# A change to a kernel

A Trainium2 kernel in Tile. Each change is traced through the code before it is run; then its result is given, and at the end why.

## The inputs

From the reference program:

~~~python
D_MODEL = 1024
BATCH = 1
SEQ = 1024
DEPTH = 1
CHUNK = 64
Q_BLOCK = 128
FOX_HEADS = 8
FOX_HEAD_DIM = 64
FOX_WIDTH = FOX_HEADS * FOX_HEAD_DIM
DIFF_HEADS = 4
DIFF_HEAD_DIM = 64
DIFF_V_DIM = 2 * DIFF_HEAD_DIM
DIFF_WIDTH = DIFF_HEADS * DIFF_V_DIM
N_BRANCH = 2
IN_COLS = 3 * FOX_WIDTH + FOX_HEADS + 3 * DIFF_WIDTH + N_BRANCH * D_MODEL
N_GROUPS = 4
EXPERTS_PER_GROUP = 8
N_EXPERTS = N_GROUPS * EXPERTS_PER_GROUP
TOP_K_EXPERT = 2
D_EXPERT = D_MODEL // 2
MOE_BLOCK = 128
EPS = 1e-6
kernel_name = "fox_diffattn_hiermoe_hybrid_block"
_drawn_inputs = setup_inputs
def setup_inputs(seed: int = 0) -> dict:
    key = jax.random.key(seed)
    ks = jax.random.split(key, 24)
    n = jax.random.normal
    f = jnp.float32
    L = DEPTH
    return {
        "x": n(ks[0], (BATCH, SEQ, D_MODEL), f),
        "g_mix": 1.0 + 0.01 * n(ks[1], (L, D_MODEL), f),
        "w_in": n(ks[2], (L, D_MODEL, IN_COLS), f) * D_MODEL ** -0.5,
        "b_fgate": 1.0 + 0.5 * n(ks[3], (L, FOX_HEADS), f),
        "b_gate": 0.1 * n(ks[4], (L, N_BRANCH * D_MODEL), f),
        "lam_q1": 0.1 * n(ks[5], (L, DIFF_HEAD_DIM), f),
        "lam_k1": 0.1 * n(ks[6], (L, DIFF_HEAD_DIM), f),
        "lam_q2": 0.1 * n(ks[7], (L, DIFF_HEAD_DIM), f),
        "lam_k2": 0.1 * n(ks[8], (L, DIFF_HEAD_DIM), f),
        "g_subln": 1.0 + 0.01 * n(ks[9], (L, DIFF_V_DIM), f),
        "w_pa": n(ks[10], (L, FOX_WIDTH, D_MODEL), f) * FOX_WIDTH ** -0.5,
        "w_pb": n(ks[11], (L, DIFF_WIDTH, D_MODEL), f) * DIFF_WIDTH ** -0.5,
        "w_o": n(ks[12], (L, D_MODEL, D_MODEL), f) * D_MODEL ** -0.5,
        "g_moe": 1.0 + 0.01 * n(ks[13], (L, D_MODEL), f),
        "w_group": n(ks[14], (L, D_MODEL, N_GROUPS), f) * D_MODEL ** -0.5,
        "b_group": 0.01 * n(ks[15], (L, N_GROUPS), f),
        "w_expert": n(ks[16], (L, D_MODEL, N_EXPERTS), f) * D_MODEL ** -0.5,
        "b_expert": 0.01 * n(ks[17], (L, N_GROUPS, EXPERTS_PER_GROUP), f),
        "w1": n(ks[18], (L, N_EXPERTS, D_MODEL, D_EXPERT), f) * D_MODEL ** -0.5,
        "w3": n(ks[19], (L, N_EXPERTS, D_MODEL, D_EXPERT), f) * D_MODEL ** -0.5,
        "w2": n(ks[20], (L, N_EXPERTS, D_EXPERT, D_MODEL), f) * D_EXPERT ** -0.5,
        "g_final": 1.0 + 0.01 * n(ks[21], (D_MODEL,), f),
    }
def setup_inputs(seed=0):
    import zlib
    import numpy as np
    out = dict(_drawn_inputs(seed))
    spreads = {}
    factors = {'g_mix': 2.918,
     'lam_q1': 8.0,
     'g_subln': 4.982,
     'g_moe': 2.984,
     'b_group': 8.0,
     'b_expert': 5.699,
     'g_final': 5.491}
    for name, (base, spread) in spreads.items():
        noise = np.random.default_rng([zlib.crc32(name.encode()), seed]).standard_normal(out[name].shape)
        drawn = base * np.exp(spread * noise) if base else spread * noise
        out[name] = __import__('jax').numpy.asarray(drawn.astype(out[name].dtype))
    for name, factor in factors.items():
        out[name] = (out[name] * factor).astype(out[name].dtype)
    return out
~~~

## The kernel

This version passes the check below. Parts that the changes do not touch are left out, as marked.

~~~python
import math
from contextlib import ExitStack
import concourse.bass as bass
import concourse.tile as tile
from concourse import mybir
from concourse._compat import with_exitstack
F32 = mybir.dt.float32
F32R = mybir.dt.float32r
BF16 = mybir.dt.bfloat16
I32 = mybir.dt.int32
AF = mybir.ActivationFunctionType
OP = mybir.AluOpType
AX = mybir.AxisListType
PSUM = bass.MemoryType.PSUM
S = 1024
D = 1024
NT = S // 128
KC = D // 128
FOX_H = 8
DIFF_H = 4
N_EXP = 32
# ... lines 22 to 29 left out
CAP = 96
# ... lines 31 to 35 left out
def split(nc, hi, lo, src, scale=None):
# ... lines 37 to 39 left out
    else:
        nc.scalar.activation(hi, src, AF.Copy, scale=scale)
        nc.vector.scalar_tensor_tensor(lo, src, scale, f32(hi), op0=OP.mult, op1=OP.subtract)
class Block:
    def __init__(self, ctx, tc, a):
        self.ctx, self.tc, self.nc, self.a = ctx, tc, tc.nc, a
    def pool(self, st, name, bufs=1, **kw):
        return st.enter_context(self.tc.tile_pool(name=name, bufs=bufs, reuse_waits="tile", **kw))
# ... lines 48 to 63 left out
    def constants_late(self):
# ... lines 65 to 69 left out
        nc.vector.tensor_scalar(self.cmask, jp, 0.0, NEG, op0=OP.is_gt, op1=OP.mult)
        self.before = c.tile([128, 128], BF16, name="before")
        nc.vector.tensor_scalar(self.before, jp, 0.0, None, op0=OP.is_gt)
# ... lines 73 to 81 left out
        nc.vector.tensor_scalar(self.bgate, self.bgate, 0.5, None, op0=OP.mult)
        nc.vector.tensor_scalar(self.gsub, self.gsub, 1.0 - LAM_INIT, None, op0=OP.mult)
        self.nlam = c.tile([128, 1], F32, name="nlam")
        with ExitStack() as st:
# ... lines 86 to 90 left out
            for i in range(2):
                nc.vector.scalar_tensor_tensor(lt[:, 2 * i], lt[:, 2 * i], 1.0, lt[:, 2 * i + 1],
                                               op0=OP.mult, op1=OP.mult, accum_out=ls[:, i:i + 1])
# ... lines 94 to 100 left out
    def rstd(self, pool, ss, n, tag, q=128):
        nc = self.nc
        m = pool.tile([q, 1], F32, name=tag + "m")
        nc.vector.tensor_scalar(m, ss, 1.0 / n, EPS, op0=OP.mult, op1=OP.add)
# ... lines 105 to 107 left out
    def stage_z1(self):
        nc, a = self.nc, self.a
        self.vscr_f = self.dram("vscr_f", [S, FOX_H, 128], F32)
        self.vscr_d = self.dram("vscr_d", [S, DIFF_H, 256], F32)
        self.ffall = self.cst.tile([128, NT, FOX_H], F32, name="ffall")
        with ExitStack() as st:
# ... lines 114 to 117 left out
            gm = gp.tile([128, D], F32, name="gm")
            W, X = {}, {}
            def load_x(t):
                X[t] = xp.tile([128, D], F32, name="xt", bufs=4)
                nc.sync.dma_start(X[t], a["x"][0, t * 128:(t + 1) * 128])
# ... lines 123 to 138 left out
            def norm(t):
                xt = X.pop(t)
                h = xp.tile([128, D], F32, name="h")
                ss = xp.tile([128, 1], F32, name="ss")
                nc.scalar.activation(h, xt, AF.Square, accum_out=ss)
                r = self.rstd(xp, ss, D, "r1")
                nc.vector.scalar_tensor_tensor(h, xt, r, gm, op0=OP.mult, op1=OP.mult)
# ... lines 146 to 191 left out
    def stage_forget(self, p, pp):
        nc = self.nc
        self.fscr = self.dram("fscr", [FOX_H, S], F32)
# ... lines 195 to 212 left out
        t1 = p.tile([8, S], F32, name="t1")
        for hb in range(2):
# ... lines 215 to 222 left out
            nc.vector.scalar_tensor_tensor(t1[:, c], ps[0:8], -1.0, t1[:, c], op0=OP.mult, op1=OP.subtract)
        nc.sync.dma_start(self.fscr, t1)
        yield
    def z2_setup(self, st):
        self.qscr_f = self.dram("qscr_f", [FOX_H, 128, S], F32)
        self.kscr_f = self.dram("kscr_f", [FOX_H, 128, S], F32)
        self.qscr_d = self.dram("qscr_d", [2 * DIFF_H, 128, S], F32)
        self.kscr_d = self.dram("kscr_d", [2 * DIFF_H, 128, S], F32)
        self.gscr = self.dram("gscr", [2 * D, S], F32)
        p = self.pool(st, "ht", side="right")
        self.hT = [p.tile([128, KC, S], F32R, name=f"ht{i}") for i in range(2)]
# ... lines 234 to 246 left out
    def z2_pieces(self, chunks):
        ahead = self.z2_weights(chunks[0][0])
        for i, c in enumerate(chunks):
            w = ahead
            for m in self.z2_chunk(*c, *w):
                yield
                if m == KC and i + 1 < len(chunks):
                    ahead = self.z2_weights(chunks[i + 1][0])
    def fill(self, n):
        self.owed += n
        while self.owed >= 1:
            self.owed -= 1
            next(self.pieces_z2, None)
    def z2_chunk(self, c0, kind, scr, j, hi, lo):
        nc = self.nc
        m = 0
        for hb in range(2):
# ... lines 264 to 276 left out
            else:
                sl = self.szp.tile([128, 512], F32, name="sl")
                split(nc, sh.bitcast(F32R), sl.bitcast(F32R), ps, 0.125 if kind == "q" else None)
                for i in range(2):
                    nc.sync.dma_start(scr[j + i, 0:64, tk], sh[64 * i:64 * i + 64])
                    nc.sync.dma_start(scr[j + i, 64:128, tk], sl[64 * i:64 * i + 64])
# ... lines 283 to 290 left out
    def att_setup(self, st):
        nc = self.nc
        self.oscr = [self.dram(f"oscr{s}", [D, S], F32) for s in range(2)]
# ... lines 294 to 304 left out
    def scores(self, Q, Qx, K, i, bias, mask):
# ... lines 306 to 308 left out
        t = self.tp.tile([128, S], F32, name="te")
        nm = None
        for c0 in range(0, n, 512):
# ... lines 312 to 320 left out
            nc.vector.tensor_tensor_reduce(out=t[:, c0:c0 + v], in0=ps[:, :v], in1=bias[:, c0:c0 + v], scale=-1.0,
                                           scalar=3.0e38 if nm is None else nm, op0=OP.add, op1=OP.min, accum_out=m)
# ... lines 323 to 340 left out
    def load_k(self, ks, h, hb):
        n = (hb + 1) * 512
        k = self.kp.tile([128, S], F32R, name="kk")
# ... lines 344 to 362 left out
    def pipeline(self, steps):
        prev = due = None
        self.late = []
        for fill, step in steps:
# ... lines 367 to 372 left out
            if prev:
                prev[0]()
# ... lines 375 to 377 left out
                due = prev[1]
            prev = scores
        prev[0]()
        for product in (due, prev[1]):
# ... lines 382 to 386 left out
    def fox_steps(self, h):
        nc = self.nc
        s = {}
        def step(i, fill):
            hb, n = i // 4, (i + 1) * 128
            if i == 0:
                s["K"] = self.load_k(self.kscr_f, h, 1)
                s["nF"] = self.bp.tile([128, S], F32, name="nF")
# ... lines 395 to 405 left out
            nc.vector.tensor_scalar(e[:, :n], e[:, :n], rs, None, op0=OP.mult)
# ... lines 407 to 410 left out
            def product():
                PT, V, q = s.pop(("PT", i - 1)), s["V"], slice(i % 4 * 128 - 128, i % 4 * 128 + 128)
# ... lines 413 to 423 left out
    def diff_bias(self):
        nc = self.nc
        self.bscr = self.dram("bscr", [DIFF_H, 128, S], F32)
        with ExitStack() as st:
            p = self.pool(st, "db")
            di = p.tile([128, S], I32, name="di")
            nc.gpsimd.iota(di, pattern=[[1, S]], base=-(S - 128), channel_multiplier=-1)
            dist = p.tile([128, S], F32, name="dist")
            nc.vector.tensor_copy(dist, di)
            nc.scalar.activation(dist, dist, AF.Abs)
            nc.vector.memset(dist[0:64, S - 64:], -NEG)
            b = p.tile([128, S], F32, name="db")
            for h in range(DIFF_H):
                nc.vector.tensor_scalar(b, dist, -(2.0 ** (-8.0 / DIFF_H * (h + 1))), None, op0=OP.mult)
                nc.sync.dma_start(self.bscr[h], b)
    def diff_steps(self, h):
        nc = self.nc
        s = {}
        def step(i, fill):
            hb, n = i // 4, (i + 1) * 128
            if i == 0:
                s["K"] = [self.load_k(self.kscr_d, 2 * h + c, 1) for c in range(2)]
                s["bias"] = self.bp.tile([128, S], F32, name="nF")
# ... lines 447 to 450 left out
            if i == 0:
                s["V"] = []
                for p in range(2):
# ... lines 454 to 456 left out
                    s["V"].append(v)
            po, rsum = s[hb]
            e1, r1 = self.scores(*s["Q"][0], s["K"][0], i, s["bias"][:, S - n:], False)
            fill(0.3)
            e2, r2 = self.scores(*s["Q"][1], s["K"][1], i, s["bias"][:, S - n:], False)
            cf = self.sp.tile([128, 1], F32, name="cf")
            nc.vector.reciprocal(cf, r2)
            nc.vector.scalar_tensor_tensor(cf, cf, self.nlam, r1, op0=OP.mult, op1=OP.mult)
            nc.vector.tensor_scalar(rsum[:, i % 4:i % 4 + 1], r1, r1, EPS, op0=OP.mult, op1=OP.mult)
            nc.vector.scalar_tensor_tensor(e1[:, :n], e2[:, :n], cf, e1[:, :n], op0=OP.mult, op1=OP.add)
# ... lines 467 to 470 left out
            def product():
                PT, V, q = s.pop(("PT", i - 1)), s["V"], slice(i % 4 * 128 - 128, i % 4 * 128 + 128)
# ... lines 473 to 480 left out
    def diff_norm(self, h, hb, po, rsum):
# ... lines 482 to 487 left out
        def factors():
# ... lines 489 to 491 left out
            ms = self.sp.tile([128, 4], F32, name="ms")
            nc.vector.scalar_tensor_tensor(ms, pr[:, 0:4], 1.0 / 128, rsum, op0=OP.mult, op1=OP.add)
            rc = self.sp.tile([128, 4], F32, name="rc")
            nc.gpsimd.tensor_tensor(rc, ms, self.mhalf[:, 0:4], op=OP.pow)
            rb.append(rc)
# ... lines 497 to 511 left out
    def proj_setup(self, sa, sb, sw):
        nc, a = self.nc, self.a
        self.x2 = self.dram("x2", [S, D], F32)
        self.h2 = self.dram("h2", [S, D], F32)
        self.ys = self.dram("ys", [2 * S, D], F32)
        self.rpsum = self.pool(sb, "ppt", 1, space=PSUM)
        self.ptb = self.rpsum.tile([CAP, 2 * N_EXP], F32, name="ptb")
# ... lines 519 to 524 left out
        self.gmoe = cp.tile([128, D], F32, name="gmoe")
        nc.sync.dma_start(self.gmoe, self.bcast(a["g_moe"]))
        wr = self.wroute = cp.tile([128, KC, N_GRP + N_EXP], F32, name="wr")
# ... lines 528 to 530 left out
        for nh in range(2):
            wop = self.pool((sb, sw)[nh], f"wo{nh}", 1, side="right")
            self.wo.append([wop.tile([128, KC, 512], F32R, name=f"wo{s}") for s in range(2)])
# ... lines 534 to 536 left out
        nc.vector.tensor_tensor(wr, wr, gcol.unsqueeze(2).to_broadcast([128, KC, N_GRP + N_EXP]), op=OP.mult)
        br = self.broute = cp.tile([128, N_GRP + N_EXP], F32, name="br")
# ... lines 539 to 564 left out
    def branches(self, hb):
# ... lines 566 to 572 left out
        Y = self.Y = [self.yp.tile([128, KC, 512], F32R, name=f"y{s}") for s in range(2)]
        for j in range(KC):
            hi, lo = self.bw.pop(j, None) or self.branch_weights(j)
            g = self.tpp.tile([128, 2, 512], F32, name="g")
            for b in range(2):
                nc.sync.dma_start(g[:, b], self.gscr[b * D + j * 128:b * D + (j + 1) * 128, tk])
            for b in range(2):
# ... lines 580 to 584 left out
                nc.vector.scalar_tensor_tensor(g[:, b], g[:, b], 1.0, ps, op0=OP.add, op1=OP.mult)
            nc.vector.tensor_add(g[:, 0], g[:, 0], g[:, 1])
            split(nc, Y[0][:, j], Y[1][:, j], g[:, 0], 0.5)
            if hb == 0:
                self.load_wo(j)
    def out_proj(self, t, nh, xt, before):
        nc, a = self.nc, self.a
        Y, wo = self.Y, self.wo[1 - nh]
# ... lines 593 to 595 left out
        for k in range(KC):
            if before and k in (3, 6):
                next(before, None)
            nc.tensor.matmul(ps, Y[0][:, k, q], wo[0][:, k], start=(k == 0), stop=False)
            nc.tensor.matmul(ps, Y[0][:, k, q], wo[1][:, k], start=False, stop=False)
            nc.tensor.matmul(ps, Y[1][:, k, q], wo[0][:, k], start=False, stop=(k == KC - 1))
        nc.vector.tensor_add(xt[:, n], ps, xt[:, n])
    def tile_norm(self, t, xt):
# ... lines 604 to 611 left out
        yield
        h = self.xpp.tile([128, D], F32, name="h2t")
        ss = self.xpp.tile([128, 1], F32, name="ss2")
        nc.vector.tensor_tensor_reduce(out=h, in0=xt, in1=xt, scale=1.0, scalar=0.0, op0=OP.mult, op1=OP.add, accum_out=ss)
        r = self.rstd(self.xpp, ss, D, "r2")
        pl = self.rpsum.tile([128, N_GRP + N_EXP], F32, name="pl")
        for k in range(KC):
            nc.tensor.matmul(pl, hT[:, k], self.wroute[:, k], start=(k == 0), stop=(k == KC - 1))
        lg = self.xpp.tile([128, N_GRP + N_EXP], F32, name="lg")
        nc.vector.scalar_tensor_tensor(lg, pl, r, self.broute, op0=OP.mult, op1=OP.add)
        nc.sync.dma_start(self.x2[rows], xt)
        with self.tc.issue_after(self.pow.ins):
            nc.gpsimd.tensor_tensor(h.rearrange("q (k p) -> q p k", k=KC), xt.rearrange("q (p k) -> q p k", k=KC),
                                    self.gmoe.rearrange("q (p k) -> q p k", k=KC), op=OP.mult)
        nc.scalar.activation(h, h, AF.Copy, scale=r)
        nc.sync.dma_start(self.h2[rows], h)
        if t < NT // 2:
            for i in range(4):
                self.ys_clear(4 * t + i)
        routed = self.route_tile(t, lg)
        yield
        self.place_tile(t, *routed)
    def route_setup(self):
        nc = self.nc
        p = self.rp = self.pool(self.ctx, "route")
        self.tbl_o = self.dram("tbl_o", [CAP * N_OVF, 2], F32)
        fill = p.tile([CAP, 2 * N_OVF], F32, name="fill")
        nc.vector.memset(fill, 0.0)
        nc.sync.dma_start(self.tbl_o.rearrange("(s e) c -> s (e c)", e=N_OVF), fill)
        self.io32 = p.tile([128, 32], F32, name="io32")
        nc.gpsimd.iota(self.io32, pattern=[[1, 32]], base=0, channel_multiplier=0, allow_small_or_imprecise_dtypes=True)
        self.rev32 = p.tile([128, 32], F32, name="rev32")
        nc.vector.tensor_scalar(self.rev32, self.io32, -1.0, 1000.0, op0=OP.mult, op1=OP.add)
        self.tok2 = p.tile([128, NT, 2], F32, name="tok2")
        nc.gpsimd.iota(self.tok2, pattern=[[128, NT], [S, 2]], base=0, channel_multiplier=1,
                       allow_small_or_imprecise_dtypes=True)
        self.yroom = p.tile([128, D], F32, name="ylast")
        self.ylast = self.yroom[:CAP]
        nc.gpsimd.memset(self.yroom, 0.0)
        self.pos = p.tile([128, NT, 2], F32, name="pos")
        self.eid = p.tile([128, NT, 2], F32, name="eid")
        self.rec = p.tile([128, NT, 2, 2], F32, name="rec")
        self.prev = p.tile([128, NT + 1, 32], BF16, name="prev")
        nc.vector.memset(self.prev[:, 0], 0.0)
        nc.vector.tensor_scalar(self.tok2, self.tok2, -PAD_ID, None, op0=OP.add)
        self.scattered = []
    def first_of(self, p, x, mx, n, tag):
        nc = self.nc
        c = p.tile([128, 32], F32, name=tag + "c")
        nc.vector.scalar_tensor_tensor(c[:, :n], x, mx, self.rev32[:, :n], op0=OP.is_equal, op1=OP.mult)
        mi = p.tile([128, 1], F32, name=tag + "i")
        nc.vector.reduce_max(mi, c[:, :n], axis=AX.X)
        return c[:, :n], mi
    def route_tile(self, t, lg):
        nc, p = self.nc, self.rwork
        gl, el = lg[:, 0:4], lg[:, 4:36]
        gm = p.tile([128, 1], F32, name="gm")
        nc.vector.reduce_max(gm, gl, axis=AX.X)
        gc, gi = self.first_of(p, gl, gm, 4, "g")
        pen = p.tile([128, 4], F32, name="pen")
        nc.vector.tensor_scalar(pen, gc, gi, NEG, op0=OP.not_equal, op1=OP.mult)
        em = p.tile([128, 4, 8], F32, name="em")
        nc.vector.tensor_tensor(em, el.rearrange("p (g e) -> p g e", g=4),
                                pen.unsqueeze(2).to_broadcast([128, 4, 8]), op=OP.add)
        x = em.rearrange("p g e -> p (g e)")
        v, oh, ix = [], [], []
        for k in range(2):
            mx = p.tile([128, 1], F32, name=f"v{k}")
            nc.vector.reduce_max(mx, x, axis=AX.X)
            c, mi = self.first_of(p, x, mx, 32, f"e{k}")
            o = p.tile([128, 32], F32, name=f"oh{k}")
            nc.vector.tensor_scalar(o, c, mi, None, op0=OP.is_equal)
            v.append(mx)
            oh.append(o)
            ix.append(mi)
            if k == 0:
                x2 = p.tile([128, 32], F32, name="em2")
                nc.vector.scalar_tensor_tensor(x2, o, NEG, x, op0=OP.mult, op1=OP.add)
# ... lines 690 to 701 stand in the diff
        gs = p.tile([128, 1], F32, name="gs")
        nc.scalar.activation(ge, gl, AF.Exp, bias=ngm, accum_out=gs)
        nv = p.tile([128, 1], F32, name="nv")
        nc.vector.tensor_scalar(nv, v[0], -1.0, None, op0=OP.mult)
        e2 = p.tile([128, 1], F32, name="e2")
        nc.scalar.activation(e2, v[1], AF.Exp, bias=nv)
        den = p.tile([128, 1], F32, name="den")
# ... lines 709 to 720 stand in the diff
        pp = self.rpsum.tile([128, 32], F32, name="pp")
        nc.tensor.matmul(pp, self.onesb, self.prev[:, t], start=True, stop=False)
        nc.tensor.matmul(pp, self.before, sel, start=False, stop=True)
        for k in range(2):
            j = p.tile([128, 32], F32, name="junk")
            nc.vector.scalar_tensor_tensor(j, pp, 1.0, oh[k], op0=OP.mult, op1=OP.mult,
                                           accum_out=self.pos[:, t, k:k + 1])
        for k in range(2):
            os = p.tile([128, CAP], F32, name="os")
            nc.vector.tensor_scalar(os, self.jcol[:, :CAP], self.pos[:, t, k:k + 1], None, op0=OP.is_equal)
            nc.tensor.matmul(self.ptb, os, rv[k].rearrange("p e c -> p (e c)"), start=(t == 0 and k == 0),
                             stop=(t == NT - 1 and k == 1))
    def tiles(self, order, after=None):
        steps, fresh, X = iter(()), False, {}
        firsts = [o for o in order if o[1] == 0]
        for t, nh in order:
            if nh == 0:
                X[t] = self.x2p.tile([128, D], F32, name="x2t") if t < NT // 2 else self.fx[t]
                self.nc.sync.dma_start(X[t], self.a["x"][0, t * 128:(t + 1) * 128])
            self.out_proj(t, nh, X[t], steps if fresh else None)
            fresh = False
            if after and (t, nh) == firsts[-1]:
                after()
            if nh == 1:
                for _ in steps:
                    pass
                steps, fresh = self.tile_norm(t, X[t]), True
        for _ in steps:
            pass
    def scatter_rows(self, tbl, idx, t, n):
        for k in range(2):
            d = self.nc.gpsimd.indirect_dma_start(
                out=tbl, out_offset=bass.IndirectOffsetOnAxis(ap=idx[:, k:k + 1], axis=0),
                in_=self.rec[:, t, k], in_offset=None, bounds_check=n - 1, oob_is_err=False)
            for o in self.scattered:
                self.tc.declare_no_dep(d.ins, o.ins, reason="no two tokens share a slot")
            self.scattered.append(d)
    def slots(self):
        nc, p = self.nc, self.rp
        tb = self.ptb.rearrange("s (e c) -> s e c", c=2)
        fi = self.rwork.tile([CAP, N_EXP], F32, name="sf")
        nc.vector.tensor_scalar(fi, tb[:, :, 0], float(S) - PAD_ID, -float(S), op0=OP.is_ge, op1=OP.mult)
        self.gi = p.tile([CAP, N_EXP], I32, name="sg")
        nc.vector.scalar_tensor_tensor(self.gi, tb[:, :, 0], PAD_ID, fi, op0=OP.add, op1=OP.add)
        self.yi = p.tile([CAP, N_EXP], I32, name="sy")
        nc.vector.tensor_scalar(self.yi, tb[:, :, 0], PAD_ID, None, op0=OP.add)
        self.wt = p.tile([CAP, N_EXP], F32, name="sw")
        self.slots_done = nc.vector.tensor_copy(self.wt, tb[:, :, 1])
    def overflow_slots(self, p, pp):
        nc = self.nc
        ps = pp.tile([128, 32], F32, name="mpt")
        nc.tensor.matmul(ps, self.onesb, self.prev[:, NT], start=True, stop=True)
        M = (S - 1) // CAP
        thr = p.tile([128, M], F32, name="othr")
        nc.gpsimd.iota(thr, pattern=[[CAP, M]], base=CAP, channel_multiplier=0, allow_small_or_imprecise_dtypes=True)
        bno = p.tile([1, N_OVF], F32, name="obno")
        nc.gpsimd.iota(bno, pattern=[[1, N_OVF]], base=0, channel_multiplier=0, allow_small_or_imprecise_dtypes=True)
        cnt = p.tile([128, 32], F32, name="cnt")
        nc.vector.tensor_copy(cnt, ps)
        wk = self.yroom[:, :672]
        gt = wk[:, :32 * M].rearrange("p (e m) -> p e m", m=M)
        nc.vector.tensor_tensor(gt, cnt.unsqueeze(2).to_broadcast([128, 32, M]),
                                thr.unsqueeze(1).to_broadcast([128, 32, M]), op=OP.is_gt)
        sums = []
        for i in range(2):
            sums.append(p.tile([128, 48], F32, name=f"osum{i}"))
            nc.gpsimd.memset(sums[i][:, :16], 0.0)
        nb = p.tile([128, 32], F32, name="nb")
        nc.vector.reduce_sum(nb, gt, axis=AX.X)
        nc.vector.tensor_copy(sums[0][:, 16:], nb)
        for i, d in enumerate((1, 2, 4, 8, 16)):
            a, b = sums[i % 2], sums[1 - i % 2]
            nc.vector.tensor_add(b[:, 16:], a[:, 16:], a[:, 16 - d:48 - d])
        inc = sums[1][:, 16:]
        ob = p.tile([128, 32], F32, name="ob")
        nc.vector.tensor_sub(ob, inc, nb)
        bl = p.tile([1, N_OVF + 1], F32, name="bl")
        le = wk[0:1].rearrange("p (b e) -> p b e", e=32)
        nc.vector.tensor_tensor(le, inc[0:1].unsqueeze(1).to_broadcast([1, N_OVF, 32]),
                                bno.unsqueeze(2).to_broadcast([1, N_OVF, 32]), op=OP.is_le)
        nc.vector.reduce_sum(bl[:, :N_OVF], le, axis=AX.X)
        nc.vector.tensor_scalar(bl[:, :N_OVF], bl[:, :N_OVF], float(N_EXP - 1), None, op0=OP.min)
# ... lines 803 to 805 left out
        pos, eid = [x.rearrange("p t k -> p (t k)") for x in (self.pos, self.eid)]
        oh = wk[:, :512].rearrange("p (t e) -> p t e", e=32)
        nc.vector.tensor_tensor(oh, self.io32.unsqueeze(1).to_broadcast([128, 2 * NT, 32]),
                                eid.unsqueeze(2).to_broadcast([128, 2 * NT, 32]), op=OP.is_equal)
        nc.vector.tensor_tensor(oh, oh, ob.unsqueeze(1).to_broadcast([128, 2 * NT, 32]), op=OP.mult)
        oo = p.tile([128, 2 * NT], F32, name="oo_")
        nc.vector.reduce_sum(oo, oh, axis=AX.X)
        po = p.tile([128, 2 * NT], F32, name="po_")
        nc.vector.tensor_scalar(po, pos, -float(CAP), float(N_OVF), op0=OP.add, op1=OP.mult)
# ... lines 815 to 818 left out
        nc.vector.reduce_sum(gs, ge, axis=AX.X)
        nc.vector.scalar_tensor_tensor(po, gs, 1.0 - float(CAP * N_OVF), po, op0=OP.mult, op1=OP.add)
        nc.vector.tensor_add(oo, oo, po)
        big = p.tile([128, 2 * NT], F32, name="big")
        nc.vector.tensor_scalar(big, pos, float(CAP), 1.0e6, op0=OP.is_lt, op1=OP.mult)
# ... lines 824 to 831 left out
    def slot(self, keep=False):
        p, i = self.free.pop(0)
        if not keep:
            self.free.append((p, i))
        return p.tile([128, 2 * D], F32, name=f"mraw{i}")
    def add_slots(self, st, n):
        p = self.pool(st, "mwr")
        self.free = [(p, i) for i in range(n)] + self.free
    def expert_piece(self, e, i):
        wi, s = divmod(i, 2)
        shape = [128, 4, D_EXP] if wi < 2 else [128, 2, D]
        raw = self.slot().rearrange("p (k n) -> p k n", k=shape[1])
        src = self.a[("w1", "w3", "w2")[wi]][0, ORDER[e] if isinstance(e, int) else e].rearrange("(p c) n -> p c n", p=128)
        d = self.nc.sync.dma_start(raw, src[:, s * shape[1]:(s + 1) * shape[1]])
        if len(self.loads) >= 3:
            self.tc.add_manual_dep(d.ins, self.loads[-3].ins.name, mybir.DependencyInfo(
                mybir.DependencyClass.Sync, mybir.DependencyReason.DATA), reason="few loads in flight")
        self.loads.append(d)
        return raw, shape
    def expert_split(self, raw, shape):
        nc = self.nc
        out = []
        for c in range(2):
            h = shape[1] // 2
            src = raw[:, c * h:(c + 1) * h]
            hi = self.wh.tile([128, D], F32R, name="mhi").rearrange("p (k n) -> p k n", k=h)
            lo = self.wh.tile([128, D], F32R, name="mlo").rearrange("p (k n) -> p k n", k=h)
            split(nc, hi, lo, src)
            out += [(hi[:, j], lo[:, j]) for j in range(h)]
        return out
    def expert_gather(self, X, gi):
        self.nc.gpsimd.indirect_dma_start(out=X, out_offset=None, in_=self.h2,
                                          in_offset=bass.IndirectOffsetOnAxis(ap=gi, axis=0),
                                          bounds_check=S - 1, oob_is_err=False)
    def expert_x(self, X):
        nc = self.nc
        XT = [self.xp.tile([128, KC, CAP], F32R, name=f"XT{s}") for s in range(2)]
        for k in range(0, KC, 4):
            pt = self.pt.tile([128, 4, CAP], F32, name="mpt")
            for j in range(4):
                nc.tensor.transpose(pt[:, j], X[:, (k + j) * 128:(k + j + 1) * 128], self.ident[:CAP, :CAP])
            split(nc, XT[0][:, k:k + 4], XT[1][:, k:k + 4], pt)
        return XT
    def expert_up(self, XT, w, m=0, mid=None):
        nc = self.nc
        ps = self.pab.tile([CAP, D_EXP], F32, name=f"m{m}", bufs=2 - m)
        for k in range(KC):
            if mid and k == 6:
                mid()
            hi, lo = w[k // 4][k % 4]
            nc.tensor.matmul(ps, XT[0][:, k], hi, start=(k == 0), stop=False)
            nc.tensor.matmul(ps, XT[0][:, k], lo, start=False, stop=False)
            nc.tensor.matmul(ps, XT[1][:, k], hi, start=False, stop=(k == KC - 1))
        return ps
    def expert_gated(self, a, b):
        nc = self.nc
        g = self.xp.tile([CAP, D_EXP], F32, name="mg", bufs=1)
        gp = g.rearrange("c (k p) -> c p k", k=4)
        nc.scalar.activation(gp, a.rearrange("c (p k) -> c p k", k=4), AF.Silu)
        self.last_mul = nc.vector.tensor_mul(gp, b.rearrange("c (p k) -> c p k", k=4), gp)
        return g
    def expert_g(self, g):
        nc = self.nc
        GT = [self.xp.tile([128, 4, CAP], F32R, name=f"GT{s}", bufs=1) for s in range(2)]
        pt = self.pt.tile([128, 4, CAP], F32, name="mpt")
        for j in range(4):
            nc.tensor.transpose(pt[:, j], g[:, j * 128:(j + 1) * 128], self.ident[:CAP, :CAP])
        split(nc, GT[0], GT[1], pt)
        return GT
    def expert_down(self, GT, w, wt, xs=None):
        nc = self.nc
        y = None if xs is not None else self.xp.tile([CAP, D], F32, name="my", bufs=1)
        ps = [self.py.tile([CAP, 512], F32, name="mpy") for _ in range(2)]
        for k in range(4):
            hi, lo = w[k // 2][k % 2]
            for n in range(2):
                nn = slice(n * 512, (n + 1) * 512)
                nc.tensor.matmul(ps[n], GT[0][:, k], hi[:, nn], start=(k == 0), stop=False)
                nc.tensor.matmul(ps[n], GT[0][:, k], lo[:, nn], start=False, stop=False)
                nc.tensor.matmul(ps[n], GT[1][:, k], hi[:, nn], start=False, stop=(k == 3))
        for n in range(2):
            nn = slice(n * 512, (n + 1) * 512)
            if xs is not None:
                nc.vector.scalar_tensor_tensor(xs[:, nn], ps[n], wt, xs[:, nn], op0=OP.mult, op1=OP.add)
            else:
                nc.scalar.activation(y[:, nn], ps[n], AF.Copy, scale=wt)
        self.down_ps = ps
        return y
    def scatter_y(self, y, yi):
        self.nc.gpsimd.indirect_dma_start(out=self.ys, out_offset=bass.IndirectOffsetOnAxis(ap=yi, axis=0),
                                          in_=y, in_offset=None, bounds_check=2 * S - 1, oob_is_err=False)
    def moe_pools(self, st, deep):
        self.xp = self.pool(st, "mx", 2 if deep else 1)
        self.wh = self.pool(st, "mwh", 8 if deep else 12)
        self.pt = self.pool(st, "mpt", 3, space=PSUM)
# ... lines 927 to 939 stand in the diff
        nc, a = self.nc, self.a
        XB = 2
        p = self.pool(st, "moe")
        X = [p.tile([CAP, D], F32, name=f"X{i}") for i in range(XB)]
        for i in range(XB):
            nc.gpsimd.memset(X[i], 0.0)
# ... lines 946 to 981 stand in the diff
                XT[e + 2] = self.expert_x(X[e % XB])
                if e + 3 < N_EXP:
                    self.expert_gather(X[(e + 1) % XB], gi[e + 3])
# ... lines 985 to 1000 stand in the diff
        nc.vector.scalar_tensor_tensor(sl[:, D:], sl[:, :D], r, self.gfin[:CAP], op0=OP.mult, op1=OP.mult)
        nc.gpsimd.indirect_dma_start(out=a["out"][0], out_offset=bass.IndirectOffsetOnAxis(ap=gi[-1], axis=0),
                                     in_=sl[:, D:], in_offset=None, bounds_check=S - 1, oob_is_err=False)
        for n in range(2):
            nc.scalar.activation(self.ylast[:, n * 512:(n + 1) * 512], self.down_ps[n], AF.Copy, scale=wt[-1])
        self.yilast = self.rp.tile([CAP, 1], I32, name="yilast")
        nc.vector.tensor_copy(self.yilast, yi[-1])
    def overflow(self):
        nc, tc = self.nc, self.tc
        n = nc.values_load(self.blk[0:1, N_OVF:N_OVF + 1], min_val=0, max_val=N_OVF)
        with tc.If(n > 0):
            self.scatter_y(self.ylast, self.yilast)
            self.overflow_scatter(self.oslots)
            with tc.For_i(0, n) as i, ExitStack() as st:
                self.free, self.loads = [], []
                self.add_slots(st, 6)
                self.moe_pools(st, False)
                X = self.xp.tile([CAP, D], F32, name="oX")
                nc.gpsimd.memset(X, 0.0)
                rec = self.xp.tile([CAP, 2], F32, name="orec")
                nc.sync.dma_start(rec, self.tbl_o.rearrange("(s e) c -> s e c", e=N_OVF)[:, bass.ds(i, 1)].rearrange("s e c -> s (e c)"))
                gy = self.xp.tile([CAP, 2], I32, name="ogy")
                fi = self.xp.tile([CAP, 1], F32, name="ofi")
                nc.vector.tensor_scalar(rec[:, 0:1], rec[:, 0:1], PAD_ID, None, op0=OP.add)
                nc.vector.tensor_scalar(fi, rec[:, 0:1], float(S), -float(S), op0=OP.is_ge, op1=OP.mult)
                nc.vector.tensor_add(gy[:, 0:1], rec[:, 0:1], fi)
                nc.vector.tensor_copy(gy[:, 1:2], rec[:, 0:1])
                self.expert_gather(X, gy[:, 0:1])
                e = nc.values_load(self.blk[0:1, bass.ds(i, 1)], engines=[mybir.EngineType.SP],
                                   min_val=0, max_val=N_EXP - 1)
                w = [self.expert_split(*self.expert_piece(e, j)) for j in range(6)]
                XT = self.expert_x(X)
                g = self.expert_gated(self.expert_up(XT, w[0:2]), self.expert_up(XT, w[2:4], 1))
                self.scatter_y(self.expert_down(self.expert_g(g), w[4:6], rec[:, 1:2]), gy[:, 1:2])
            with ExitStack() as st:
                p = self.pool(st, "ofin", 1)
                y = lambda: p.tile([128, 2 * D], F32, name="ofy", bufs=12)
# ... lines 1038 to 1045 stand in the diff
    def final_rows(self, tile, X):
        nc = self.nc
        self.gfin = tile()[:, :D]
        nc.sync.dma_start(self.gfin, self.bcast(self.a["g_final"]))
        ts = [t for t in range(NT) if t not in X]
        for t in ts[::2]:
            x = tile()
            for i in range(2):
# ... lines 1054 to 1068 stand in the diff
        nc.scalar.activation(junk, x, AF.Square, accum_out=ss)
        r = self.rstd(self.fp, ss, D, f"rf{t % 2}")
        nc.vector.scalar_tensor_tensor(y, x, r, self.gfin, op0=OP.mult, op1=OP.mult)
        self.nc.sync.dma_start(self.a["out"][0, t * 128:(t + 1) * 128], y)
    def run(self):
        self.constants()
        with ExitStack() as st:
            self.z2_setup(st)
            self.stage_z1()
            self.constants_late()
            self.route_setup()
            self.diff_bias()
            with self.tc.manual_schedule(engines={mybir.EngineType.PE}):
                with ExitStack() as sh:
                    self.att_setup(sh)
                    self.z2_all()
                    share = lambda steps, n: [(f * n / sum(g for g, _ in steps), s) for f, s in steps]
                    fox = [s for h in range(FOX_H) for s in self.fox_steps(h)]
                    diff = [s for h in range(DIFF_H) for s in self.diff_steps(h)]
                    self.pipeline(share(fox, 14 * 2 * KC) + share(diff, 12.5 * 2 * KC))
                sa = ExitStack()
                self.proj_first(sa)
                self.fill(2 * 2 * KC)
        with ExitStack() as sm:
            with ExitStack() as sb:
                sw = sb.enter_context(ExitStack())
                with sa:
                    self.proj_setup(sa, sb, sw)
                    self.branches(0)
                    self.tiles([(t, n) for t in range(4) for n in range(2)])
                    self.branches(1)
                fx = self.pool(sm, "fx4")
                self.fx = {t: fx.tile([128, D], F32, name=f"fx{t}") for t in range(NT // 2, NT)}
                self.moe_prefetch(sm)
                self.tiles([(t, n) for t in range(4, 8) for n in range(2)],
                           lambda: (sw.close(), self.more_pieces(sm, 3)))
                self.slots()
            with self.tc.manual_schedule(engines={mybir.EngineType.PE}):
                self.stage_moe(sm)
        self.overflow()
@with_exitstack
def hybrid_block_kernel(ctx: ExitStack, tc: tile.TileContext, **a):
    Block(ctx, tc, a).run()
_INS = ['x', 'g_mix', 'w_in', 'b_fgate', 'b_gate', 'lam_q1', 'lam_k1', 'lam_q2', 'lam_k2', 'g_subln',
        'w_pa', 'w_pb', 'w_o', 'g_moe', 'w_group', 'b_group', 'w_expert', 'b_expert', 'w1', 'w3', 'w2', 'g_final']
def kernel(**inputs):
    import numpy as _np
    import concourse.bacc as _bacc
    import concourse.tile as _tile
    from concourse import mybir as _mybir
    from concourse.bass_utils import run_bass_kernel_spmd as _run
    nc = _bacc.Bacc("TRN2", target_bir_lowering=False, num_devices=1)
    arrays, args = {}, {}
    for name in _INS:
        v = _np.ascontiguousarray(inputs[name])
        arrays[f"in_{name}_dram"] = v
        args[name] = nc.dram_tensor(f"in_{name}_dram", v.shape, _mybir.dt.from_np(v.dtype), kind="ExternalInput").ap()
    args["out"] = nc.dram_tensor("out_dram", (1, S, D), F32, kind="ExternalOutput").ap()
    with _tile.TileContext(nc) as tc:
        hybrid_block_kernel(tc, **args)
    r = _run(nc, [arrays], core_ids=[0])
    return r.results[0]["out_dram"]
~~~

## The check

Each version is built for the chip and then run in the instruction-level simulator with its race detector on. The run must end, and the outputs must be finite and agree with the reference within bounds. A version can fail by a data race, a semaphore race, a deadlock, NaN or inf, wrong values, a read of memory that it has not written, or a refusal by the build. The simulator fills memory that was never written with NaN and refuses most reads of bytes that still belong to an earlier tile. Tile gives a tile its slot at its first write; tiles of one tag take their slots in the order in which the code first writes them, while other ready work may be reordered; a deadlock over slots is found when the kernel is built.

## Change 1, to the kernel above

~~~diff
--- before.py
+++ after.py
@@ -690,12 +690,6 @@
                 x = x2
         sel = p.tile([128, 32], BF16, name="sel")
         nc.vector.tensor_add(sel, oh[0], oh[1])
-        for k in range(2):
-            nc.vector.tensor_scalar(self.eid[:, t, k:k + 1], ix[k], -1.0, 1000.0, op0=OP.mult, op1=OP.add)
-        sw = p.tile([128, 1], F32, name="sw")
-        nc.vector.tensor_scalar(sw, ix[0], ix[1], float(S), op0=OP.is_lt, op1=OP.mult)
-        nc.vector.tensor_add(self.rec[:, t, 0, 0:1], self.tok2[:, t, 0:1], sw)
-        nc.vector.tensor_sub(self.rec[:, t, 1, 0:1], self.tok2[:, t, 1:2], sw)
         ngm = p.tile([128, 1], F32, name="ngm")
         nc.vector.tensor_scalar(ngm, gm, -1.0, None, op0=OP.mult)
         ge = p.tile([128, 4], F32, name="ge")
@@ -709,12 +703,18 @@
         nc.vector.scalar_tensor_tensor(den, e2, 1.0, gs, op0=OP.add, op1=OP.mult)
         nc.vector.reciprocal(self.rec[:, t, 0, 1:2], den)
         nc.vector.tensor_mul(self.rec[:, t, 1, 1:2], self.rec[:, t, 0, 1:2], e2)
-        nc.vector.tensor_add(self.prev[:, t + 1], self.prev[:, t], sel)
         rv = []
         for k in range(2):
             rv.append(p.tile([128, 32, 2], F32, name=f"rv{k}"))
             nc.vector.tensor_tensor(rv[k], oh[k].unsqueeze(2).to_broadcast([128, 32, 2]),
                                     self.rec[:, t, k].unsqueeze(1).to_broadcast([128, 32, 2]), op=OP.mult)
+        nc.vector.tensor_add(self.prev[:, t + 1], self.prev[:, t], sel)
+        for k in range(2):
+            nc.vector.tensor_scalar(self.eid[:, t, k:k + 1], ix[k], -1.0, 1000.0, op0=OP.mult, op1=OP.add)
+        sw = p.tile([128, 1], F32, name="sw")
+        nc.vector.tensor_scalar(sw, ix[0], ix[1], float(S), op0=OP.is_lt, op1=OP.mult)
+        nc.vector.tensor_add(self.rec[:, t, 0, 0:1], self.tok2[:, t, 0:1], sw)
+        nc.vector.tensor_sub(self.rec[:, t, 1, 0:1], self.tok2[:, t, 1:2], sw)
         return oh, sel, rv
     def place_tile(self, t, oh, sel, rv):
         nc, p = self.nc, self.rwork
@@ -927,13 +927,17 @@
         self.pab = self.pool(st, "mpab", 2, space=PSUM)
         self.py = self.pool(st, "mpy", 2, space=PSUM)
     def moe_prefetch(self, st):
-        self.free, self.pieces, self.loads = [], {}, []
+        self.free, self.pieces, self.loads, self.nsplit = [], {}, [], 0
+        use = sorted(((e, m) for e in range(N_EXP) for m in range(3)), key=lambda x: 3 * x[0] + (-0.5, 1, 3)[x[1]])
+        self.order = [(e, 2 * m + i) for e, m in use for i in range(2)]
         self.more_pieces(st, 8)
     def more_pieces(self, st, n):
         self.add_slots(st, n)
-        i = len(self.loads)
-        for j in range(i, i + n):
-            self.pieces[divmod(j, 6)] = self.expert_piece(*divmod(j, 6))
+        self.load_ahead()
+    def load_ahead(self):
+        while self.order and len(self.loads) - self.nsplit < len(self.free):
+            x = self.order.pop(0)
+            self.pieces[x] = self.expert_piece(*x)
     def ys_clear(self, t):
         self.nc.sync.dma_start(self.ys[t * 128:(t + 1) * 128], self.yroom)
     def stage_moe(self, st):
@@ -946,36 +950,39 @@
         self.moe_pools(st, True)
         gi, yi, wt = [[x[:, o:o + 1] for o in ORDER] for x in (self.gi, self.yi, self.wt)]
         def weights(e, ms):
-            with self.tc.issue_after(self.slots_done.ins):
-                return [self.expert_split(*self.pieces.pop((e, 2 * m + i))) for m in ms for i in range(2)]
+            out = []
+            for m in ms:
+                for i in range(2):
+                    with self.tc.issue_after(self.slots_done.ins):
+                        out.append(self.expert_split(*self.pieces.pop((e, 2 * m + i))))
+                    self.nsplit += 1
+                    self.load_ahead()
+            return out
         for e in range(2):
             self.expert_gather(X[e], gi[e])
-        XT = {e: self.expert_x(X[e]) for e in range(2)}
+        XT = {0: self.expert_x(X[0])}
         self.expert_gather(X[0], gi[2])
         up0 = self.expert_up(XT[0], weights(0, [0]))
         for e in range(N_EXP):
             last = e == N_EXP - 1
-            if not last:
-                for i in range(6):
-                    if (e + 1, i) not in self.pieces:
-                        self.pieces[e + 1, i] = self.expert_piece(e + 1, i)
             if e == N_EXP - 4:
                 XS = self.final_rows(lambda: self.slot(True), self.fx)
-                Y = self.final_load(self.slot, 0)
-            if e == N_EXP - 3:
                 sl = self.slot(True)[:CAP]
+                self.final_add(XS, 0)
                 for half, src in ((0, self.x2), (1, self.ys)):
                     nc.gpsimd.indirect_dma_start(out=sl[:, half * D:(half + 1) * D], out_offset=None, in_=src,
                                                  in_offset=bass.IndirectOffsetOnAxis(ap=gi[-1], axis=0),
                                                  bounds_check=S - 1, oob_is_err=False)
-                nc.vector.tensor_add(sl[:, :D], sl[:, :D], sl[:, D:])
             if last:
-                Y = self.final_load(self.slot, 1)
+                self.final_add(XS, 1)
             g = self.expert_gated(up0, self.expert_up(XT.pop(e), weights(e, [1]), 1))
+            ahead = None if last else weights(e + 1, [0])
             w = weights(e, [2])
+            if e == 0:
+                XT[1] = self.expert_x(X[1])
             GT = []
             if not last:
-                up0 = self.expert_up(XT[e + 1], weights(e + 1, [0]), mid=lambda: GT.extend(self.expert_g(g)))
+                up0 = self.expert_up(XT[e + 1], ahead, mid=lambda: GT.extend(self.expert_g(g)))
             else:
                 GT = self.expert_g(g)
             if e + 2 < N_EXP:
@@ -985,16 +992,14 @@
             y = self.expert_down(GT, w, wt[e], sl if last else None)
             if not last:
                 self.scatter_y(y, yi[e])
-            if N_EXP - 4 <= e < N_EXP - 2:
-                for t in range(NT)[e % 2 * 4:e % 2 * 4 + 4]:
-                    nc.vector.tensor_add(XS[t], XS[t], Y[t])
+            if e == N_EXP - 2:
+                nc.vector.tensor_add(sl[:, :D], sl[:, :D], sl[:, D:])
             if e == 3:
                 self.oslots = self.overflow_slots(p, self.pt)
         self.fp = p
         junk = self.slot(True)
         for t in range(NT):
-            nc.vector.tensor_add(XS[t], XS[t], Y[t])
-            self.final_norm(t, XS[t], junk[:, t % 2 * D:(t % 2 + 1) * D], Y[t])
+            self.final_norm(t, XS[t], junk[:, t % 2 * D:(t % 2 + 1) * D], XS[t])
         ss = p.tile([CAP, 1], F32, name="ssl")
         nc.scalar.activation(sl[:, D:], sl[:, :D], AF.Square, accum_out=ss)
         r = self.rstd(p, ss, D, "rl", CAP)
@@ -1038,8 +1043,7 @@
                 X = self.final_rows(y, {})
                 self.fp = p
                 for k in range(2):
-                    for t, r in self.final_load(y, k).items():
-                        nc.vector.tensor_add(X[t], X[t], r)
+                    self.final_add(X, k)
                 for t in range(NT):
                     o = y()
                     self.final_norm(t, X[t], o[:, :D], o[:, D:])
@@ -1054,15 +1058,9 @@
                 X[t + i] = x[:, i * D:(i + 1) * D]
                 nc.sync.dma_start(X[t + i], self.x2[(t + i) * 128:(t + i + 1) * 128])
         return X
-    def final_load(self, tile, k):
-        Y = {}
-        for t in range(0, NT, 2):
-            y = tile()
-            self.nc.sync.dma_start(y.rearrange("p (t d) -> p t d", t=2),
-                                   self.ys[k * S + t * 128:k * S + (t + 2) * 128].rearrange("(t p) d -> p t d", p=128))
-            for i in range(2):
-                Y[t + i] = y[:, i * D:(i + 1) * D]
-        return Y
+    def final_add(self, X, k):
+        for t in range(NT):
+            self.nc.gpsimd.dma_start(X[t], self.ys[k * S + t * 128:k * S + (t + 1) * 128], accum_op=OP.add)
     def final_norm(self, t, x, junk, y):
         nc = self.nc
         ss = self.fp.tile([128, 1], F32, name=f"ssf{t % 2}")
~~~

### Trace

1. The hunks in order.
 - `route_tile`: the `eid` writes, `sw`, and the two writes of `self.rec[:, t, k, 0:1]` move from before `ngm` to after the `rv` loop. The `prev` add also moves after that loop.
 - `moe_prefetch`, `more_pieces` and `load_ahead`: expert pieces are loaded in a sorted order, gated by `len(self.loads) - self.nsplit < len(self.free)`. This touches tags `mraw{i}`.
 - `weights`: it splits one piece at a time, counts `nsplit` and loads ahead.
 - `stage_moe`: `XT[1]` is made inside e=0, `weights(e + 1, [0])` precedes `weights(e, [2])`, the `sl` gathers move to e=28, and `final_load` plus adds become `final_add`.
 - Tail and `overflow`: `final_norm` writes in place over `XS[t]`, and the overflow path uses `final_add`.
 - `final_add`: eight accumulating DMAs from the gpsimd queue, [128, 1024] F32 each.

2. Who writes the bytes that the moved code touches? `rv[k]` is formed from `self.rec[:, t, k].unsqueeze(1).to_broadcast([128, 32, 2])`. `rec` is [128, NT, 2, 2], so `self.rec[:, t, k]` is [128, 2]: column 0 is the token number and column 1 the weight. Both columns are read, since the broadcast has last dimension 2.

3. Trip t=0. Before the `rv` loop the new code writes `self.rec[:, 0, 0, 1:2]` by `reciprocal` and `self.rec[:, 0, 1, 1:2]` by `tensor_mul`. These are column 1 only. Column 0 is written by `nc.vector.tensor_add(self.rec[:, t, 0, 0:1], self.tok2[:, t, 0:1], sw)` and the matching `tensor_sub`, which now come after the loop. Tile keeps a read traced before a write in front of that write, so reordering cannot bring the write forward.

4. Could another line have set column 0? `route_setup` is printed whole. It has `self.rec = p.tile([128, NT, 2, 2], F32, name="rec")` and no memset of it; the memsets are on `fill`, `yroom` and `prev[:, 0]`. No other printed line before `route_tile` writes `rec`. The t index differs on every trip, so t=1 and t=7 also read a fresh column 0 and no stale value from t-1 fills it. The read at t=0, k=0 is therefore of 4 bytes per partition that `rec` never wrote.

5. What do those bytes hold? The `route` pool opens in `run` after `stage_z1`, whose pools closed with its `ExitStack`. Its tiles are small except `yroom` (4096 bytes). The region freed by `gm` (4096 bytes), four `xt` slots and the weights is the natural place for them, though the allocator's addresses are not printed. If so, the bytes belong to an earlier tile and the simulator refuses the read. If they were never touched, they are NaN. Either way the first wrong act is the read at t=0.

6. `eid` and `prev` after the move: `prev[:, t + 1]` reads `prev[:, t]` and `sel`, both already written. `place_tile(t)` reads `prev[:, t]`, written on trip t-1. `eid` is read only in `overflow_slots`, after all tiles. `ix[k]` and `sw` tiles are read in the same call that wrote them. These close.

7. Piece order. The keys are 3e-0.5, 3e+1 and 3e+3. Sorted: (0,0) -0.5, (0,1) 1, (1,0) 2.5, (0,2) 3, (1,1) 4, (2,0) 5.5, (1,2) 6. The consumer takes weights(0,[0]), then (0,[1]), (1,[0]), (0,[2]), then (1,[1]), (2,[0]), (1,[2]). They agree. At the end (31,1) is 94 and (31,2) is 96, and `None if last` skips (32,0). Every pop finds its key.

8. Slots. Eight, then three more make 11, and the guard lets 11 loads be outstanding. After each split `nsplit` rises and one load enters the slot just read. At e=28, `gfin`, two row pairs (t = 0 to 3, with `fx` holding 4 to 7) and `sl` take 4 kept slots, leaving 7. Do these heads hold unsplit pieces? They do: (28,1) twice and (29,0) twice. Their new writers wait for splits traced a little later. Those splits need only data already requested and `mhi`/`mlo` buffers.

9. Does that close into a cycle? Each `weights` call of one m takes 4 of the 8 `mhi` buffers. At (28,[1]) and (29,[0]) the holders freed earlier are `up` and `down` of e=27, which need nothing from e=28. `XT[28]` and `XT[29]` exist by then. The gather for e=31 is traced behind `final_add`, but nothing in those splits needs it. No cycle appears.

10. `final_add` at e=28 reads rows 0..S-1 of `ys`. `sw` puts the lower expert id of a token in the first half. Whether the last four experts of `ORDER` never write that half depends on `ORDER`, whose line is left out. The removed `final_load(self.slot, 0)` stood at the same point. For k=1 at the last expert, only expert 31's own scatter is outstanding, and its rows are rewritten through `sl`.

11. Is the accumulate legal? The Trainium skill's DMA page allows accumulation only on SWDGE, and this one is issued from gpsimd with F32 on both sides. The same page warns that an accumulate beside another access of the same bytes can lose data. The k=0 and k=1 adds hit the same `X[t]`, as do the loads before them; Tile sees these as tracked write-after-write dependencies and emits the semaphores.

12. `final_norm(t, XS[t], junk, XS[t])` uses x and y as the same tile. `Square` writes `junk`, and the scalar_tensor_tensor reads x and writes y at identical addresses, element for element. There is no partial overlap, and the per-partition `r` is a separate tile. `sl` is added at e=30, after its gathers and before its use in `expert_down` at e=31.

13. Weighing. The unwritten column 0 of `rec` is read on the first routed tile on every schedule, long before any expert code. The remaining changes show no fault. One label fits the event: a refused or unwritten read. The region was very probably used by `stage_z1` tiles, so the read should be refused. The forecast is a failure by a read of memory not written by its tile.

Verdict before the run: it reads memory that it has not written, or goes out of bounds (chance of passing: 2 in 100).

### Result

The version read memory that it had not written, or went out of bounds.

~~~text
RuntimeError: Attempt to read data for sbuf tensor rec_1358 (id: 122) accessed memory that's potentially conflicting with
  - wraw_548 (line 125, id: 69)
~~~

## Trying a fix

Steps 3 and 4 found this: the `rv` loop reads column 0 of `rec` before the moved writes. In the message, `rec_1358` (id 122) is that tile, and `wraw_548` (line 125, id 69) is the earlier owner of its bytes, confirming step 5's stale-owner case.

~~~diff
--- before.py
+++ after.py
@@ -704,4 +704,8 @@
         nc.vector.reciprocal(self.rec[:, t, 0, 1:2], den)
         nc.vector.tensor_mul(self.rec[:, t, 1, 1:2], self.rec[:, t, 0, 1:2], e2)
+        sw = p.tile([128, 1], F32, name="sw")
+        nc.vector.tensor_scalar(sw, ix[0], ix[1], float(S), op0=OP.is_lt, op1=OP.mult)
+        nc.vector.tensor_add(self.rec[:, t, 0, 0:1], self.tok2[:, t, 0:1], sw)
+        nc.vector.tensor_sub(self.rec[:, t, 1, 0:1], self.tok2[:, t, 1:2], sw)
         rv = []
         for k in range(2):
@@ -712,8 +716,4 @@
         for k in range(2):
             nc.vector.tensor_scalar(self.eid[:, t, k:k + 1], ix[k], -1.0, 1000.0, op0=OP.mult, op1=OP.add)
-        sw = p.tile([128, 1], F32, name="sw")
-        nc.vector.tensor_scalar(sw, ix[0], ix[1], float(S), op0=OP.is_lt, op1=OP.mult)
-        nc.vector.tensor_add(self.rec[:, t, 0, 0:1], self.tok2[:, t, 0:1], sw)
-        nc.vector.tensor_sub(self.rec[:, t, 1, 0:1], self.tok2[:, t, 1:2], sw)
         return oh, sel, rv
     def place_tile(self, t, oh, sel, rv):
~~~

Both columns of `self.rec[:, t, k]` are now written before either `rv[k]` reads them, while the `eid` writes and the `prev` add stay late. No tile or byte is added. The main risk is a fault that the refused read hid: the sorted loads over 11 slots, the 4 kept slots at e=28, or the accumulating DMAs. Their counts and orders close on recounting, so passing is likely. Chance of passing: 85 in 100.

The patched version passed the check.

The pass confirms that filling column 0 of `rec` before the `rv` loop ends the refused read, and that the fault hid no second one that this check finds. The patched version was not run on a chip. It cures the fault and gives up only the late place of `sw` and the two column 0 writes; the `eid` writes and the `prev` add stay late. No other printed place shows the slip.

## Why change 1 failed

The check's description gives the deciding rule: most reads of bytes that still belong to an earlier tile are refused, and the read of `rec` was one of them. Before the change, both column 0 writes stood ahead of `ngm`, so program order put them before the `rv` reads, and Tile kept it so.

A chip would be harmed too (not run): leftover bytes would enter `rv`, then `ptb` column 0, from which `slots` makes the indices `gi` and `yi`.

The trace in hindsight. Steps 2 to 4 decided it. Step 5's placement was a guess from unprinted addresses; the message bears out its case of an earlier tile's bytes.

Step 9 holds in "the holders freed earlier are `up` and `down` of e=27, which need nothing from e=28" if e=27 means the loop trip, not the expert. Eight `mhi` buffers cover two calls, so (28,[1]) takes those of (28,[0]), expert 28's own first up weights, and (29,[0]) takes those of (27,[2]); both are read in trip 27. Its no-cycle finding stands: the patched version passed with these lines.

Two sentences are too wide. In step 8, "After each split `nsplit` rises and one load enters the slot just read" fails at e=28: with 7 slots left and 11 loads outstanding, the first four splits bring no load. It fails again once `self.order` is empty. In step 6, `prev[:, t]` is written on trip t-1 only from t=1 on; `prev[:, 0]` comes from the memset in `route_setup`.

That pass also settles, for this check and its inputs only, the doubts of steps 8, 10 and 11, step 10 having rested on the left-out `ORDER`.

To carry over. When writes to parts of a tile are moved later, or reads earlier, list the elements that each read now ahead of those writes covers, broadcasts of the whole slice included, and find for each an earlier write of the value that the read needs.
